# Gate-up epilogue and handover to the seven-product down projection: last feed-forward tile of each chunk split into per-block pieces, with weight-split work on ScalarE, GpSimd and VectorE rescheduled

A Trainium2 kernel in raw Bass, reviewed for correctness before it was run.

## The reference

~~~python
import jax, jax.numpy as jnp
from jax import lax
import numpy as np
D_MODEL = 1024
BATCH = 1
SEQ = 512
DEPTH = 2
DEC_BATCH = 1
DEC_SEQ = 64
PAST_LEN = 512
CHUNK = 64
Q_BLOCK = 128
HEAD_DIM = 64
N_HEADS = (3 * D_MODEL // 4) // HEAD_DIM
MIX_WIDTH = N_HEADS * HEAD_DIM
MEM_WIDTH = D_MODEL // 4
N_MEM_HEADS = MEM_WIDTH // HEAD_DIM
N_MEM = 256
D_FF = -(-8 * D_MODEL // (3 * 256)) * 256
N_FOX = (DEPTH + 1) // 2
N_SB = DEPTH // 2
FOX_IN = 3 * MIX_WIDTH + N_HEADS + MEM_WIDTH
SB_IN = 3 * MIX_WIDTH + MEM_WIDTH
EPS = 1e-6
SCALE = HEAD_DIM ** -0.5
kernel_name = "fox_stickbreak_memory_streaming_step"
def rmsnorm(x, g):
    xf = x.astype(jnp.float32)
    y = xf * lax.rsqrt(jnp.mean(xf * xf, axis=-1, keepdims=True) + EPS)
    return (y * g.astype(jnp.float32)).astype(x.dtype)
def to_blocks(a):
    b, t = a.shape[:2]
    return jnp.moveaxis(a.reshape((b, t // Q_BLOCK, Q_BLOCK) + a.shape[2:]), 1, 0)
def from_blocks(a):
    a = jnp.moveaxis(a, 0, 1)
    return a.reshape((a.shape[0], a.shape[1] * a.shape[2]) + a.shape[3:])
def fox_block(q, k, v, cq, ck, qpos, kpos):
    s = jnp.einsum('bqhd,bkhd->bhqk', q.astype(jnp.float32), k.astype(jnp.float32)) * SCALE
    s = s + jnp.transpose(cq, (0, 2, 1))[..., :, None] - jnp.transpose(ck, (0, 2, 1))[..., None, :]
    mask = kpos[None, :] <= qpos[:, None]
    p = jax.nn.softmax(jnp.where(mask, s, -jnp.inf), axis=-1)
    return jnp.einsum('bhqk,bkhd->bqhd', p.astype(v.dtype), v)
def sb_block(q, k, v, qpos, kpos):
    z = jnp.einsum('bqhd,bkhd->bhqk', q.astype(jnp.float32), k.astype(jnp.float32)) * SCALE
    mask = kpos[None, :] < qpos[:, None]
    u = jnp.where(mask, jax.nn.log_sigmoid(-z), 0.0)
    rest = lax.cumsum(u, axis=3, reverse=True) - u
    a = jnp.where(mask, jnp.exp(jax.nn.log_sigmoid(z) + rest), 0.0)
    return jnp.einsum('bhqk,bkhd->bqhd', a.astype(v.dtype), v)
def mem_attend(qm, mk, mv):
    s = jnp.einsum('bqhd,bmhd->bhqm', qm.astype(jnp.float32), mk.astype(jnp.float32)) * SCALE
    p = jax.nn.softmax(s, axis=-1)
    return jnp.einsum('bhqm,bmhd->bqhd', p.astype(mv.dtype), mv)
def heads(a, n):
    b, t = a.shape[:2]
    return a.reshape(b, t, n, HEAD_DIM)
def fox_mixer(hn, w_in, b_f, past):
    proj = hn @ w_in
    q, k, v, fg, qm = jnp.split(proj, [MIX_WIDTH, 2 * MIX_WIDTH, 3 * MIX_WIDTH, 3 * MIX_WIDTH + N_HEADS], axis=-1)
    q, k, v = heads(q, N_HEADS), heads(k, N_HEADS), heads(v, N_HEADS)
    logf = jax.nn.log_sigmoid((fg + b_f).astype(jnp.float32))
    t = hn.shape[1]
    if past is None:
        c = jnp.cumsum(logf, axis=1)
        pos = jnp.arange(t)
        def body(a):
            qb, cb, pb = a
            return fox_block(qb, k, v, cb, c, pb, pos)
        o = from_blocks(lax.map(body, (to_blocks(q), to_blocks(c), pos.reshape(-1, Q_BLOCK))))
    else:
        pk, pv, plf = past
        p_len = pk.shape[1]
        k_all = jnp.concatenate([pk.astype(k.dtype), k], axis=1)
        v_all = jnp.concatenate([pv.astype(v.dtype), v], axis=1)
        c_all = jnp.cumsum(jnp.concatenate([plf.astype(jnp.float32), logf], axis=1), axis=1)
        o = fox_block(q, k_all, v_all, c_all[:, p_len:], c_all, p_len + jnp.arange(t), jnp.arange(p_len + t))
    return o, heads(qm, N_MEM_HEADS), (k, v, logf)
def sb_mixer(hn, w_in, past):
    proj = hn @ w_in
    q, k, v, qm = jnp.split(proj, [MIX_WIDTH, 2 * MIX_WIDTH, 3 * MIX_WIDTH], axis=-1)
    q, k, v = heads(q, N_HEADS), heads(k, N_HEADS), heads(v, N_HEADS)
    t = hn.shape[1]
    if past is None:
        pos = jnp.arange(t)
        def body(a):
            qb, pb = a
            return sb_block(qb, k, v, pb, pos)
        o = from_blocks(lax.map(body, (to_blocks(q), pos.reshape(-1, Q_BLOCK))))
    else:
        pk, pv = past
        p_len = pk.shape[1]
        k_all = jnp.concatenate([pk.astype(k.dtype), k], axis=1)
        v_all = jnp.concatenate([pv.astype(v.dtype), v], axis=1)
        o = sb_block(q, k_all, v_all, p_len + jnp.arange(t), jnp.arange(p_len + t))
    return o, heads(qm, N_MEM_HEADS), (k, v)
def finish_layer(x, o_mix, qm, mk, mv, w_out, g_ffn, w_gate_up, w_down):
    b, t = x.shape[:2]
    o_mem = mem_attend(qm, mk, mv)
    o = jnp.concatenate([o_mix.reshape(b, t, MIX_WIDTH), o_mem.reshape(b, t, MEM_WIDTH)], axis=-1)
    x = x + o @ w_out
    gate, up = jnp.split(rmsnorm(x, g_ffn) @ w_gate_up, 2, axis=-1)
    return x + (jax.nn.silu(gate) * up) @ w_down
def setup_inputs(seed: int = 0) -> dict:
    key = jax.random.key(seed)
    ks = jax.random.split(key, 24)
    nrm = lambda k, shape, s=1.0: jax.random.normal(k, shape, jnp.float32) * s
    return {
        "x_prompt": nrm(ks[0], (BATCH, SEQ, D_MODEL)),
        "x_sample": nrm(ks[1], (DEC_BATCH, DEC_SEQ, D_MODEL)),
        "mem_prompt": nrm(ks[2], (BATCH, N_MEM, D_MODEL)),
        "cache_fox_k": nrm(ks[3], (N_FOX, DEC_BATCH, PAST_LEN, N_HEADS, HEAD_DIM)),
        "cache_fox_v": nrm(ks[4], (N_FOX, DEC_BATCH, PAST_LEN, N_HEADS, HEAD_DIM)),
        "cache_fox_logf": jax.nn.log_sigmoid(2.0 + nrm(ks[5], (N_FOX, DEC_BATCH, PAST_LEN, N_HEADS))),
        "cache_sb_k": nrm(ks[6], (N_SB, DEC_BATCH, PAST_LEN, N_HEADS, HEAD_DIM)),
        "cache_sb_v": nrm(ks[7], (N_SB, DEC_BATCH, PAST_LEN, N_HEADS, HEAD_DIM)),
        "cache_mem_k": nrm(ks[8], (DEPTH, DEC_BATCH, N_MEM, N_MEM_HEADS, HEAD_DIM)),
        "cache_mem_v": nrm(ks[9], (DEPTH, DEC_BATCH, N_MEM, N_MEM_HEADS, HEAD_DIM)),
        "g_mix": 1.0 + nrm(ks[10], (DEPTH, D_MODEL), 0.02),
        "w_in_fox": nrm(ks[11], (N_FOX, D_MODEL, FOX_IN), D_MODEL ** -0.5),
        "b_f": 2.0 + nrm(ks[12], (N_FOX, N_HEADS), 0.5),
        "w_in_sb": nrm(ks[13], (N_SB, D_MODEL, SB_IN), D_MODEL ** -0.5),
        "g_mem": 1.0 + nrm(ks[14], (DEPTH, D_MODEL), 0.02),
        "w_mem_kv": nrm(ks[15], (DEPTH, D_MODEL, 2 * MEM_WIDTH), D_MODEL ** -0.5),
        "w_out": nrm(ks[16], (DEPTH, MIX_WIDTH + MEM_WIDTH, D_MODEL), (MIX_WIDTH + MEM_WIDTH) ** -0.5),
        "g_ffn": 1.0 + nrm(ks[17], (DEPTH, D_MODEL), 0.02),
        "w_gate_up": nrm(ks[18], (DEPTH, D_MODEL, 2 * D_FF), D_MODEL ** -0.5),
        "w_down": nrm(ks[19], (DEPTH, D_FF, D_MODEL), D_FF ** -0.5),
        "g_final": 1.0 + nrm(ks[20], (D_MODEL,), 0.02),
    }
def reference(x_prompt, x_sample, mem_prompt, cache_fox_k, cache_fox_v, cache_fox_logf, cache_sb_k, cache_sb_v,
              cache_mem_k, cache_mem_v, g_mix, w_in_fox, b_f, w_in_sb, g_mem, w_mem_kv, w_out, g_ffn,
              w_gate_up, w_down, g_final):
    xp, xs = x_prompt, x_sample
    fk_p, fv_p, fl_p, sk_p, sv_p, mk_p_l, mv_p_l = [], [], [], [], [], [], []
    fk_s, fv_s, fl_s, sk_s, sv_s = [], [], [], [], []
    for i in range(DEPTH):
        j = i // 2
        mkv = rmsnorm(mem_prompt, g_mem[i]) @ w_mem_kv[i]
        mk_p, mv_p = jnp.split(mkv, 2, axis=-1)
        mk_p, mv_p = heads(mk_p, N_MEM_HEADS), heads(mv_p, N_MEM_HEADS)
        mk_p_l.append(mk_p)
        mv_p_l.append(mv_p)
        hp = rmsnorm(xp, g_mix[i])
        hs = rmsnorm(xs, g_mix[i])
        if i % 2 == 0:
            op, qmp, (k, v, lf) = fox_mixer(hp, w_in_fox[j], b_f[j], None)
            os_, qms, (k2, v2, lf2) = fox_mixer(hs, w_in_fox[j], b_f[j],
                                                (cache_fox_k[j], cache_fox_v[j], cache_fox_logf[j]))
            fk_p.append(k); fv_p.append(v); fl_p.append(lf)
            fk_s.append(k2); fv_s.append(v2); fl_s.append(lf2)
        else:
            op, qmp, (k, v) = sb_mixer(hp, w_in_sb[j], None)
            os_, qms, (k2, v2) = sb_mixer(hs, w_in_sb[j], (cache_sb_k[j], cache_sb_v[j]))
            sk_p.append(k); sv_p.append(v)
            sk_s.append(k2); sv_s.append(v2)
        xp = finish_layer(xp, op, qmp, mk_p, mv_p, w_out[i], g_ffn[i], w_gate_up[i], w_down[i])
        xs = finish_layer(xs, os_, qms, cache_mem_k[i].astype(xs.dtype), cache_mem_v[i].astype(xs.dtype),
                          w_out[i], g_ffn[i], w_gate_up[i], w_down[i])
    y_prompt = rmsnorm(xp, g_final)
    y_sample = rmsnorm(xs, g_final)
    return (y_prompt, y_sample,
            jnp.stack(fk_p), jnp.stack(fv_p), jnp.stack(fl_p), jnp.stack(sk_p), jnp.stack(sv_p),
            jnp.stack(mk_p_l), jnp.stack(mv_p_l),
            jnp.stack(fk_s), jnp.stack(fv_s), jnp.stack(fl_s), jnp.stack(sk_s), jnp.stack(sv_s))
_drawn_inputs = setup_inputs
def setup_inputs(seed=0):
    import zlib
    import numpy as np
    out = dict(_drawn_inputs(seed))
    spreads = {}
    factors = {'g_mem': 2.76, 'g_ffn': 2.871, 'g_final': 8.632, 'cache_sb_k': 8.0, 'cache_sb_v': 3.172}
    for name, (base, spread) in spreads.items():
        noise = np.random.default_rng([zlib.crc32(name.encode()), seed]).standard_normal(out[name].shape)
        drawn = base * np.exp(spread * noise) if base else spread * noise
        out[name] = __import__('jax').numpy.asarray(drawn.astype(out[name].dtype))
    for name, factor in factors.items():
        out[name] = (out[name] * factor).astype(out[name].dtype)
    return out
~~~

## The kernel before

This version passed the check below.

Parts that the change does not touch are left out, as marked.

~~~python
from contextlib import ExitStack
import concourse.bass as bass
import concourse.mybir as mybir
import numpy as np
from concourse.alu_op_type import AluOpType as ALU
F32 = mybir.dt.float32
F32R = mybir.dt.float32r
BF16 = mybir.dt.bfloat16
ACT = mybir.ActivationFunctionType
AX = mybir.AxisListType.X
P = 128
D_MODEL = 1024
SEQ = 512
DEC = 64
PAST = 512
DEPTH = 2
HD = 64
HEADS = 12
N_MEM = 256
MEM_HEADS = 4
D_FF = 2816
EPS = 1e-6
SCALE = HD ** -0.5
BIG = 1e30
TOK = DEC + SEQ
HALF = TOK // 2
KT = D_MODEL // P
FT = D_FF // P
PAIRS = HEADS // 2
MEM_PAIRS = MEM_HEADS // 2
QT = SEQ // P
MB = N_MEM // P
KEYS_S = PAST + DEC
SLAB = KT * P
IN_TILES = 2 + 3 * PAIRS
OUT_TILES = KT
GU_TILES = 2 * FT
CHUNKS = (6, 8, 8)
CHUNK0 = (0, 6, 14)
OUT_PAIRS = KT // 2
PRODUCTS = 7
CHUNK_PRODUCTS = OUT_PAIRS * PRODUCTS
LAYER_PRODUCTS = len(CHUNKS) * CHUNK_PRODUCTS
RING = 3
QCOLS = 4 * P
MKV_TILES = 4
MKV_SLABS = DEPTH * MKV_TILES
LAYER_TILES = IN_TILES + OUT_TILES + GU_TILES
LAYER_SLABS = IN_TILES + OUT_TILES + GU_TILES
ATTNS = MEM_PAIRS + PAIRS
UNITS = 2 * QT + 1
C_ID, C_MEAN, C_FOX, C_FOXS, C_SBN, C_SBNS, C_END = 0, 128, 256, 384, 448, 576, 640
SPARE = range(2, MKV_SLABS)
X_BESIDE = ((), (), (0, 1), (2,), (3,), (4,), (5,), (6, 7))
POOL_OUT = (0, 3)
# ... lines 56 to 58 left out
def build(nc, x_t, mem_t, w_mkv, w_in, w_f, w_out, w_gu, w_dn, gains, b_f, ck, cv, clf, cmk, cmv,
# ... lines 60 to 62 left out
    def sb(name, shape, dt=F32, stack=ctx):
        return stack.enter_context(nc.sbuf_tensor(name, shape, dt))
# ... lines 65 to 132 left out
    psum = lambda name, shape: ctx.enter_context(nc.psum_tensor(name, shape, F32))
# ... lines 134 to 137 left out
    sem = lambda name: ctx.enter_context(nc.semaphore(name))
# ... lines 139 to 183 left out
    cum_made = sem("cum_made")
    clf_in = sem("clf_in")
    lf_stored = sem("lf_stored")
    cum_out = sem("cum_out")
    gated = sem("gated")
    silu_made = sem("silu_made")
    prod_made = sem("prod_made")
    fhi_made = sem("fhi_made")
    flo_made = sem("flo_made")
    d_in = [sem(f"d_in{i}") for i in range(3)]
    sums_made = sem("sums_made")
    dhi_made = sem("dhi_made")
    dlo_made = sem("dlo_made")
    d_done = sem("d_done")
    x_added = sem("x_added")
    x_gained = sem("x_gained")
    y_made = sem("y_made")
    y_made_pool = sem("y_made_pool")
    y_stored = sem("y_stored")
    cum_dram = nc.dram_tensor("cum_dram", (HEADS, PAST + TOK), F32).ap()
    ident = cst[:, C_ID:C_ID + P]
    mean = cst[:, C_MEAN:C_MEAN + P]
    def raw(s, par, cols=SLAB):
        return spare[s - 2] if isinstance(s, int) and s in SPARE else w_raw[:, par, 0:cols]
    def halves(tile):
        return tile.rearrange("p (h c) -> p h c", h=2)
    def layer_slab(layer):
        return MKV_SLABS + layer * LAYER_SLABS
    def gu_slab(layer):
        return layer_slab(layer) + IN_TILES + OUT_TILES
    def layer_tile(layer):
        return MKV_SLABS + layer * LAYER_TILES
    LAYER_USE = [2, 8 + ATTNS * UNITS, 12 + 2 * ATTNS * UNITS]
    def attn_use(layer, a):
        return LAYER_USE[layer] + (4 if layer == 0 else 2) + a * UNITS
    MEM_ROUNDS = 2 * QT + 1
    PAIR_ROUNDS = 1 + 2 * QT + 2
    LAYER_ROUNDS = MEM_PAIRS * MEM_ROUNDS + PAIRS * PAIR_ROUNDS
    class Call:
        def __init__(self, layer, half, par, mem=False, tiles=(), spread=(0,) * UNITS, fill=0):
            self.layer, self.par, self.mem = layer, par, mem
            self.a = a = half * 2 + par
            self.last = isinstance(a, int) and a == ATTNS - 1
            self.stick = layer == 1 and not mem
            self.pair = None if mem else a - MEM_PAIRS
            self.o_tile = PAIRS + a if mem else a - MEM_PAIRS
# ... lines 230 to 253 left out
        def parts(self, u):
            w = self.width(u)
            if w > 512:
                return [(score[:, self.buf(u), 0:PAST], slice(0, PAST)), (out_ps[:, 0:DEC], slice(PAST, w))]
            return [(score[:, self.buf(u), 0:w], slice(0, w))]
        def width(self, u):
            if u == 2 * QT:
# ... lines 261 to 264 left out
    def calls(eng, layer, call):
# ... lines 266 to 270 left out
        pair0 = pair(1, 0, 5)
        last = Call(layer, ATTNS // 2 - 1, 1, False, [(IN_TILES, "o"), (IN_TILES + 1, "o")],
                    (0, 1, 2, 1, 1, 0, 0, 1, 1) + (1,) * 7)
        call(mem0, None, mem1)
        call(mem1, mem0, pair0)
        call(pair0, mem1, pair(1, 1, 8))
        with eng.Fori(0, (PAIRS - 2) // 2) as i:
            odd, even = pair(i + 1, 1, 8, i), pair(i + 2, 0, 11, i)
            call(odd, pair(i + 1, 0, 5, i), even)
            call(even, odd, pair(i + 2, 1, 14, i))
        call(last, pair(ATTNS // 2 - 1, 0, 5), None)
    def f_tile(j):
        chunk = max(c for c in range(len(CHUNKS)) if CHUNK0[c] <= j)
        i, odd = divmod(j - CHUNK0[chunk], 2)
        return CHUNK0[chunk] + odd * (CHUNKS[chunk] // 2) + i
    def d_pair(layer, chunk, m):
        return (layer * len(CHUNKS) + chunk) * OUT_PAIRS + m
    def d_weight(pair, r):
        return (d_raw[:, 0, :], d_sum[:, 0, :], d_sum[:, 1, :], d_raw[:, 3 - pair % 2, :],
                d_sum[:, 0, :], d_sum[:, 1, :], d_raw[:, 2 + pair % 2, :])[r]
    F_OF = (0, 1, 4, 2, 5, 3, 6)
    ADD_TO = ((0, 0), (1, 1), (0, 1), (0, 0), (1, 1), (0, 1), (1, 0))
    def d_bank(pair, r):
        if r % 2 == 0:
            return score[:, pair % 2, 0:HALF]
        return turned[:, 0:HALF] if r == 3 else out_ps[:, 0:HALF]
    block = ctx.enter_context(nc.Block())
    @block.sync
    def _(sp):
        def slab(s, par, src, cols=SLAB):
            if isinstance(s, int) and s in SPARE:
                sp.dma_start(raw(s, par), src).then_inc(spare_in[s - 2], 16)
                return
            at_least(sp, wlo_made, s - 7 if isinstance(s, int) and s < 10 else s - 1)
            sp.dma_start(w_raw[:, par, 0:cols], src).then_inc(w_arrived[par], 16)
        def cache(layer, half, par, mem):
            c = Call(layer, half, par, mem)
# ... lines 308 to 340 left out
        for layer in range(DEPTH):
# ... lines 342 to 345 left out
            if layer:
                sp.wait_ge(d_done, LAYER_PRODUCTS * layer)
            else:
                sp.wait_ge(wlo_made, MKV_SLABS)
# ... lines 350 to 369 left out
            def blocks(chunk, m):
# ... lines 371 to 373 left out
                if pair:
                    sp.wait_ge(dlo_made, (pair - 1) * PRODUCTS + 1)
                    sp.wait_ge(sums_made, (pair - 1) * 4 + 3)
                sp.dma_start(d_raw[:, 0:2, 0:cols],
                             w_dn[layer, 2 * m:2 * m + 2, :, first].rearrange("a p c -> p a c")).then_inc(d_in[0], 16)
                if pair:
                    sp.wait_ge(dlo_made, (pair - 1) * PRODUCTS + 4)
                    sp.wait_ge(sums_made, (pair - 1) * 4 + 4)
                sp.dma_start(d_raw[:, 2 + pair % 2, 0:cols], w_dn[layer, 2 * m + 1, :, second]) \
                    .then_inc(d_in[1 + pair % 2], 16)
                if pair:
                    sp.wait_ge(dlo_made, (pair - 1) * PRODUCTS + 7)
                sp.dma_start(d_raw[:, 3 - pair % 2, 0:cols], w_dn[layer, 2 * m, :, second]) \
                    .then_inc(d_in[2 - pair % 2], 16)
            for t in range(2):
                gate_up(t)
            for chunk, count in enumerate(CHUNKS):
# ... lines 391 to 393 left out
                if chunk == 0:
                    sp.wait_ge(slab_done, gu_slab(layer))
                    sp.wait_ge(kv_stored, 32 * PAIRS * (layer + 1))
                blocks(chunk, 0)
# ... lines 398 to 417 left out
    def _(pool):
        def low(s, par, cols=SLAB):
            pool.wait_ge(whi_made, s + 1)
            pool.tensor_tensor(w_lo[par][:, 0:cols], raw(s, par, cols),
                               w_hi[par][:, 0:cols].bitcast(F32), ALU.subtract).then_inc(wlo_made, 1)
        def add_square(norm, m):
            if m:
# ... lines 425 to 429 left out
        def zero_rows(layer):
# ... lines 431 to 433 left out
            for n, tile in enumerate(tiles):
                pool.memset(tile, 0.0).then_inc(zeroed, 1)
                pool.wait_ge(zeroed, len(tiles) * layer + n + 1)
        for n in range(2):
            tiles = slice(n * KT // 2, (n + 1) * KT // 2)
# ... lines 439 to 450 left out
        for layer in range(DEPTH):
# ... lines 452 to 454 left out
            else:
                pool.wait_ge(d_done, LAYER_PRODUCTS * layer)
            zero_rows(layer)
            with pool.Fori(1, IN_TILES // 2) as i:
# ... lines 459 to 470 left out
            def sums(chunk, m):
# ... lines 472 to 474 left out
                def first():
                    if pair:
                        pool.wait_ge(dlo_made, (pair - 1) * PRODUCTS + 5)
                    pool.wait_ge(d_in[0], 16 * (pair + 1))
                    pool.wait_ge(d_in[1 + pair % 2], 16 * (pair + 1))
                    pool.tensor_tensor(one, a21, a22, ALU.add).then_inc(sums_made, 1)
                def second():
                    if pair:
                        pool.wait_ge(dlo_made, (pair - 1) * PRODUCTS + 6)
                    pool.wait_ge(sums_made, pair * 4 + 1)
                    pool.tensor_tensor(two, one, a11, ALU.subtract).then_inc(sums_made, 1)
                def third():
                    pool.wait_ge(dlo_made, pair * PRODUCTS + 2)
                    pool.wait_ge(sums_made, pair * 4 + 2)
                    pool.tensor_tensor(one, a11, a21, ALU.subtract).then_inc(sums_made, 1)
                def fourth():
                    pool.wait_ge(dlo_made, pair * PRODUCTS + 3)
                    pool.wait_ge(d_in[2 - pair % 2], 16 * (pair + 1))
                    pool.tensor_tensor(two, a12, two, ALU.subtract).then_inc(sums_made, 1)
                return first, second, third, fourth
            for chunk, count in enumerate(CHUNKS):
                ahead = 2 * (CHUNK0[chunk] + count)
                nxt = [t for t in range(ahead, ahead + 2) if t < GU_TILES or layer < DEPTH - 1]
                first, second, third, fourth = sums(chunk, 0)
                for t in range(2 * CHUNK0[chunk] + 2, ahead):
                    if t == ahead - 1:
                        first()
                        second()
                    low(gu_slab(layer) + t, t % 2)
                third()
                for t in nxt[0:1]:
                    low(gu_slab(layer) + t, t % 2)
                fourth()
                for t in nxt[1:2]:
                    low(gu_slab(layer) + t, t % 2)
                for m in range(1, OUT_PAIRS):
                    for made in sums(chunk, m):
                        made()
                    if chunk == len(CHUNKS) - 1:
                        for n in range(2 * m - 2, 2 * m):
                            add_square(2 * layer + 2, n)
            for n in range(KT - 2, KT):
                if n < KT - 1 or layer < DEPTH - 1:
                    add_square(2 * layer + 2, n)
        for k in POOL_OUT:
            pool.wait_ge(rstd_made, 2 * DEPTH + 2)
            pool.wait_ge(x_gained, POOL_OUT.index(k) + 1)
            pool.tensor_tensor(x[:, k, :], x[:, k, :], rstd[:, :], ALU.mult).then_inc(y_made_pool, 1)
    @block.tensor
    def _(pe):
        def passes(par, k, hi, lo, tpar, first, last):
            width = hi.shape[-1]
            cuts = ((0, HALF), (HALF, TOK)) if width == TOK else ((0, width),)
            parts = ((w_hi, hi), (w_hi, lo), (w_lo, hi))
            for n, (w, a) in enumerate(parts):
                for h, (c0, c1) in enumerate(cuts):
                    mm = pe.matmul(acc[:, tpar, h, 0:c1 - c0], w[par][:, k * P:(k + 1) * P], a[:, c0:c1],
                                   start=first and n == 0, stop=last and n == 2)
            return mm
        def begin(s, t):
            pe.wait_ge(wlo_made, s + 1)
            at_least(pe, acc_free, t - 1)
        def product(s, t, par, tpar, hi, lo, kts=KT, k0=0, first=True, last=True, before=None):
            begin(s, t)
            for k in range(kts):
                if before is not None:
                    before(k0 + k)
                mm = passes(par, k, hi[:, k0 + k, :], lo[:, k0 + k, :], tpar,
                            first and k == 0, last and k == kts - 1)
            mm.then_inc(slab_done, 1)
        def norm_sum(norm, use):
            pe.wait_ge(sq_added, (KT - 1) * (norm + 1))
# ... lines 547 to 557 left out
        for s in range(MKV_SLABS):
            layer = s // MKV_TILES
            product(s, s, s % 2, s % 2, m_hi[layer], m_lo[layer],
                    before=lambda k: pe.wait_ge(m_lo_made, KT * layer + k + 1))
            if s == 1:
                pe.wait_ge(const_in, 16)
# ... lines 564 to 621 left out
        def values_sample(c):
# ... lines 623 to 632 left out
            mm.then_inc(out_ready, 1)
        def attention(c, prev, nxt):
            done = [0]
            def fill(pieces):
                for g in range(done[0], done[0] + pieces):
# ... lines 638 to 646 left out
                    else:
                        mm = passes(slot, k, xg_hi[:, k, :], xg_lo[:, k, :], slot, k == 0, k == KT - 1)
                        if k == KT - 1:
                            mm.then_inc(slab_done, 1)
                done[0] += pieces
            if prev is None:
# ... lines 653 to 676 left out
            if nxt is None:
# ... lines 678 to 686 left out
                for n in range(2):
                    passes(n, PAIRS - 1, o_hi[:, PAIRS - 1, :], o_lo[:, PAIRS - 1, :], n, False, True) \
                        .then_inc(slab_done, 1)
                    if n == 0:
                        fill(2)
        for layer in range(DEPTH):
            s0, t0 = layer_slab(layer), layer_tile(layer)
            product(s0, t0, 0, 0, xg_hi, xg_lo,
                    before=lambda k: pe.wait_ge(xlo_made, KT * 2 * layer + k + 1))
            if layer == 0:
                turn_mem(MKV_SLABS - 1)
# ... lines 698 to 722 left out
            with pe.Fori(1, OUT_TILES // 2) as i:
                for j in range(2):
                    product(i * 2 + (so + j), i * 2 + (to + j), j, j, o_hi, o_lo)
            sg, tg = so + OUT_TILES, to + OUT_TILES
            product(sg, tg, 0, 0, xg_hi, xg_lo,
                    before=lambda k: pe.wait_ge(xlo_made, KT * (2 * layer + 1) + k + 1))
            norm_sum(2 * layer + 1, attn_use(layer, ATTNS))
            for j in range(1, 4):
                product(sg + j, tg + j, j % 2, j % 2, xg_hi, xg_lo)
            def down(chunk, m):
                pair, kts = d_pair(layer, chunk, m), CHUNKS[chunk] // 2
                for r in range(PRODUCTS):
                    n = pair * PRODUCTS + r
                    bank, f = d_bank(pair, r), F_OF[r]
                    pe.wait_ge(dlo_made, n + 1)
                    if r == 0:
                        at_least(pe, x_added, (pair - 1) * PRODUCTS)
                    elif r == 1:
                        at_least(pe, x_added, (pair - 1) * PRODUCTS + 6)
                    elif r == 2:
                        pe.wait_ge(x_added, pair * PRODUCTS + 1)
                    elif r == 4:
                        pe.wait_ge(x_added, pair * PRODUCTS + 3)
                    elif r == 6:
                        pe.wait_ge(x_added, pair * PRODUCTS + 5)
                    for k in range(kts):
                        if m == 0 and r in (0, 2):
                            pe.wait_ge(flo_made, layer * FT + CHUNK0[chunk] + 2 * k + (1 if r == 0 else 2))
                        hi, lo = (w[:, n % RING, k * P:(k + 1) * P] for w in (d_hi, d_lo))
                        for q, (w, a) in enumerate(((hi, f_hi), (hi, f_lo), (lo, f_hi))):
                            mm = pe.matmul(bank, w, a[:, f, k, :], start=(k == 0 and q == 0 and r in (0, 1, 3)),
                                           stop=(k == kts - 1 and q == 2), skip_group_check=True)
                    mm.then_inc(d_done, 1)
            for chunk, count in enumerate(CHUNKS):
                first, last = max(1, CHUNK0[chunk] // 2), (CHUNK0[chunk] + count) // 2
                with pe.Fori(first, last) as i:
                    for j in range(4):
                        product(i * 4 + (sg + j), i * 4 + (tg + j), j % 2, j % 2, xg_hi, xg_lo)
                if chunk == 0:
                    pe.wait_ge(score_free, attn_use(layer, ATTNS) + 2)
                    pe.wait_ge(turned_free, 2 * DEPTH + 1 + (layer + 1) * LAYER_ROUNDS)
                for m in range(OUT_PAIRS):
                    down(chunk, m)
# ... lines 766 to 768 left out
        for h in range(2):
            cols = slice(h * HALF, (h + 1) * HALF)
            pe.matmul(score[:, h, 0:HALF], mean, sumsq[:, cols], start=True, stop=False)
            pe.matmul(score[:, h, 0:HALF], mean, work_c[:, (KT - 1) % 2, cols],
                      start=False, stop=True).then_inc(score_ready, 1)
    @block.scalar
    def _(act):
        def high(s, par, cols=SLAB):
            if isinstance(s, int) and s in SPARE:
                act.wait_ge(spare_in[s - 2], 16)
            else:
                act.wait_ge(w_arrived[par], 16 if isinstance(s, int) and s < 2 else (s - par) * 8 - 32)
            at_least(act, slab_done, s - 1)
            act.activation(w_hi[par][:, 0:cols], raw(s, par, cols), ACT.Copy).then_inc(whi_made, 1)
        def factor(use, width=TOK):
            act.wait_ge(score_ready, use + 2)
            out = rstd[:, 0:width]
            act.activation(halves(out), score[:, :, 0:width // 2], ACT.Ln, bias=eps[:, :]).then_inc(score_free, 2)
            act.drain()
            act.activation(out, out, ACT.Exp, scale=-0.5).then_inc(rstd_made, 1)
        def split_x(norm, m, g):
            if norm % 2:
                act.wait_ge(x_new, KT * (norm // 2) + m + 1)
            elif norm:
                last = d_pair(norm // 2 - 1, len(CHUNKS) - 1, m // 2)
                act.wait_ge(x_added, last * PRODUCTS + 6 + m % 2)
            if g is not None:
                act.activation(xg_hi[:, m, :], x[:, m, :], ACT.Copy,
# ... lines 797 to 821 left out
        for s in range(MKV_SLABS):
# ... lines 823 to 833 left out
            if s == 6:
                act.wait_ge(wf_in, 32)
                act.activation(wf_hi[:, :], wf_raw[:, :], ACT.Copy).then_inc(wf_hi_made, 1)
            for m in X_BESIDE[s]:
                split_x(0, m, 0)
        act.wait_ge(const_in, 16)
        act.activation(ident_b[:, :], ident, ACT.Copy)
        act.activation(mask_b[:, :], cst[:, C_SBN:C_END], ACT.Copy).then_inc(masks_made, 1)
        copy_mem(MKV_SLABS - 1)
        def softplus(c, u):
# ... lines 844 to 852 left out
        def exponential(c, u):
            b, w = c.buf(u), c.width(u)
            act.wait_ge(exp_in, c.unit + (u + 1))
            if c.stick:
                act.activation(work_b[:, b, 0:w], work_a[:, b, 0:w], ACT.Exp).then_inc(probs_ready, 1)
            else:
                act.activation(work_b[:, b, 0:w], work_a[:, b, 0:w], ACT.Exp, bias=least[:, b:b + 1],
                               scale=-1.0, accum_out=total[:, b:b + 1]).then_inc(exp_out, 1)
        def copy_round(n, out, src):
            act.wait_ge(turned_ready, n + 1)
            act.activation(out, src, ACT.Copy).then_inc(turned_free, 1)
        def copy_turned(c, u):
            n = c.width(u) // P
# ... lines 866 to 876 left out
        def out_high(c, n):
# ... lines 878 to 886 left out
            last.then_inc(out_hi, 1)
        def attention(c, prev, nxt):
            if prev is None and c.stick:
                softplus(c, 0)
# ... lines 891 to 922 left out
        for layer in range(DEPTH):
# ... lines 924 to 937 left out
            if layer == 0:
                act.wait_ge(turned_ready, 2 * DEPTH + 1)
                act.activation(cq[:, :, :], turned[:, 0:QT * HEADS].rearrange("p (i h) -> p i h", i=QT),
                               ACT.Copy)
                for hd in range(2):
                    rows = slice(hd * HD, (hd + 1) * HD)
                    last = act.activation(cq_s[rows, :],
                                          turned[rows, QT * HEADS + hd:(QT + 1) * HEADS:2], ACT.Copy)
                last.then_inc(turned_free, 1)
                act.wait_ge(mem_stored, 16 * MKV_SLABS)
            calls(act, layer, attention)
            for m in range(OUT_TILES):
                if m < OUT_TILES - 1:
                    high(s0 + IN_TILES + m + 2, m % 2)
                split_x(2 * layer + 1, m, 4 + layer)
            high(s0 + IN_TILES + OUT_TILES + 1, 1)
            sg = gu_slab(layer)
            def gate_up(j):
                n = j + (layer * FT + 1)
                more = j < FT - 1 or layer < DEPTH - 1
                if more:
                    high(j * 2 + (sg + 2), 0)
                if j == 0:
                    factor(attn_use(layer, ATTNS))
                act.wait_ge(gated, n)
                act.activation(work_b[:, 0, :], work_a[:, 0, :], ACT.Silu).then_inc(silu_made, 1)
                if more:
                    high(j * 2 + (sg + 3), 1)
                act.wait_ge(prod_made, n)
                chunk = max(c for c in range(len(CHUNKS)) if CHUNK0[c] <= j)
                i, odd = divmod(j - CHUNK0[chunk], 2)
                if i == 0 and not odd:
                    at_least(act, d_done, d_pair(layer, chunk, 0) * PRODUCTS)
                own = slice(2, PRODUCTS) if odd else slice(0, 2)
                src = f_new[:, 3:8, :] if odd else f_new[:, 0:2, :]
                act.activation(f_hi[:, own, i, :], src, ACT.Copy).then_inc(fhi_made, 1)
            def d_high(chunk, p):
                m, r = divmod(p, PRODUCTS)
                pair, cols = d_pair(layer, chunk, m), CHUNKS[chunk] * HD
                n = pair * PRODUCTS + r
                at_least(act, d_done, n - RING + 1)
                if r == 0:
                    act.wait_ge(d_in[0], 16 * (pair + 1))
                elif r == 3:
                    act.wait_ge(d_in[2 - pair % 2], 16 * (pair + 1))
                elif r == 6:
                    act.wait_ge(d_in[1 + pair % 2], 16 * (pair + 1))
                else:
                    act.wait_ge(sums_made, pair * 4 + (1, 2, 0, 3, 4)[r - 1])
                act.activation(d_hi[:, n % RING, 0:cols], d_weight(pair, r)[:, 0:cols], ACT.Copy) \
                    .then_inc(dhi_made, 1)
            def split_new(m):
                split_x(2 * layer + 2, m, 1 if layer == 0 else None)
                if layer == DEPTH - 1 and m in POOL_OUT:
                    act.drain()
                    act.activation(x[:, m, :], x[:, m, :], ACT.Copy,
                                   scale=gain[:, 6 * KT + m:6 * KT + m + 1]).then_inc(x_gained, 1)
            act.wait_ge(kv_stored, 32 * PAIRS * (layer + 1))
            for chunk, count in enumerate(CHUNKS):
                for j in range(CHUNK0[chunk], CHUNK0[chunk] + count):
                    if j == CHUNK0[chunk] + count - 1:
                        for p in range(RING):
                            d_high(chunk, p)
                    gate_up(j)
                if chunk == len(CHUNKS) - 1:
                    act.preload_act_table_set("natural_log_exp_and_others")
                for p in range(CHUNK_PRODUCTS):
                    if p + RING < CHUNK_PRODUCTS:
                        d_high(chunk, p + RING)
                    m, r = divmod(p, PRODUCTS)
                    if chunk == len(CHUNKS) - 1:
                        if r == 6:
                            split_new(2 * m)
                        elif r == 0 and m:
                            split_new(2 * m - 1)
                if chunk == len(CHUNKS) - 1:
                    split_new(KT - 1)
        factor(LAYER_USE[DEPTH])
    @block.vector
    def _(dve):
        def x_low(norm, m, g):
            dve.wait_ge(xhi_made, KT * norm + m + 1)
            dve.scalar_tensor_tensor(out=xg_lo[:, m, :], in0=x[:, m, :],
                                     scalar=gain[:, g * KT + m:g * KT + m + 1],
                                     in1=xg_hi[:, m, :].bitcast(F32), op0=ALU.mult,
                                     op1=ALU.subtract).then_inc(xlo_made, 1)
        def mem_low(layer, ks):
            for k in ks:
                dve.wait_ge(m_hi_made, layer * KT + k + 1)
                c = (2 + layer) * KT + k
                dve.scalar_tensor_tensor(out=m_lo[layer][:, k, :], in0=m_raw[:, k, :], scalar=gain[:, c:c + 1],
                                         in1=m_hi[layer][:, k, :].bitcast(F32), op0=ALU.mult,
                                         op1=ALU.subtract).then_inc(m_lo_made, 1)
        dve.memset(eps[:, :], EPS).then_inc(eps_set, 1)
        def low(s):
            dve.wait_ge(whi_made, s + 1)
            dve.tensor_tensor(w_lo[s % 2][:, :], raw(s, s % 2), w_hi[s % 2][:, :].bitcast(F32),
                              ALU.subtract).then_inc(wlo_made, 1)
        low(0)
        dve.wait_ge(gain_in, 16)
# ... lines 1038 to 1043 left out
        for s in range(MKV_SLABS):
            layer, c = divmod(s, MKV_TILES)
            dve.wait_ge(slab_done, s + 1)
            out = mk[:, layer, c, :] if c < 2 else mvt[:, 2 * layer + c - 2, :]
            dve.tensor_tensor(out, acc[:, s % 2, 0, 0:N_MEM], rstd[:, 0:N_MEM], ALU.mult) \
# ... lines 1049 to 1057 left out
        for m in X_BESIDE[MKV_SLABS - 1]:
            x_low(0, m, 0)
        def tile_out(slab, tpar, outs):
            dve.wait_ge(slab_done, slab + 1)
            for out, rows, scale in outs:
                src = acc[rows, tpar, :, 0:HALF]
# ... lines 1064 to 1069 left out
        def queries(slab, tpar, par, scale):
            dve.wait_ge(slab_done, slab + 1)
            for hd in range(2):
                rows, cols = slice(hd * HD, (hd + 1) * HD), slice(hd * DEC, (hd + 1) * DEC)
# ... lines 1074 to 1118 left out
        def normalize(c, u):
# ... lines 1120 to 1123 left out
            dve.tensor_scalar(work_b[:, b, 0:w], work_b[:, b, 0:w], inv[:, b:b + 1], None,
                              ALU.mult).then_inc(probs_ready, 1)
        def out_low(c, n):
            dve.wait_ge(out_hi, c.out + (n + 1))
# ... lines 1128 to 1137 left out
        def fill_out(c, n):
# ... lines 1139 to 1152 left out
            dve.sem_inc(acc_free, 1)
        def attention(c, prev, nxt):
            if prev is None:
                front(c, 0)
# ... lines 1157 to 1175 left out
        for layer in range(DEPTH):
# ... lines 1177 to 1181 left out
            if layer == 0:
# ... lines 1183 to 1194 left out
                for c0, c1 in ((0, KEYS_S), (KEYS_S, PAST + TOK)):
                    dve.tensor_tensor_scan(cum[:, c0:c1], lf[:, c0:c1], lf[:, c0:c1], 0.0,
                                           ALU.add, ALU.bypass)
                dve.drain()
                dve.tensor_copy(dup[:, 0:DEC], cum[:, PAST:KEYS_S])
                dve.tensor_copy(dup[:, DEC:P], cum[:, PAST:KEYS_S]).then_inc(cum_made, 1)
            queries(s0 + 1, 1, 1, -SCALE).then_inc(qkv_ready, 1)
            dve.drain()
            dve.sem_inc(acc_free, 1)
            if layer == 0:
                dve.wait_ge(turned_free, 2 * DEPTH + 1)
            calls(dve, layer, attention)
            def residual(slab, m):
                dve.wait_ge(slab_done, slab + 1)
                dve.tensor_tensor(halves(x[:, m, :]), acc[:, m % 2, :, 0:HALF], halves(x[:, m, :]),
                                  ALU.add).then_inc(x_new, 1)
                dve.drain()
                dve.sem_inc(acc_free, 1)
            for m in range(OUT_TILES):
                residual(s0 + IN_TILES + m, m)
                if m == 0:
                    low(s0 + IN_TILES + 2)
                x_low(2 * layer + 1, m, 4 + layer)
            sg = gu_slab(layer)
            dve.wait_ge(rstd_made, 2 * layer + 3)
            def gate_up(j):
                n = layer * FT + 1
                chunk = max(c for c in range(len(CHUNKS)) if CHUNK0[c] <= j)
                i, odd = divmod(j - CHUNK0[chunk], 2)
                tile_out(j * 2 + sg, 0, [(work_a[:, 0, :], slice(0, P), None)]).then_inc(gated, 1)
                dve.drain()
                dve.sem_inc(acc_free, 1)
                tile_out(j * 2 + (sg + 1), 1, [(work_c[:, 0, :], slice(0, P), None)])
                dve.drain()
                dve.sem_inc(acc_free, 1)
                dve.wait_ge(silu_made, j + n)
                new = lambda c0, c1: f_new[:, c0:c1, :]
                prod = f_new[:, 3:5, :] if odd else f_new[:, 0:3:2, :]
                dve.tensor_tensor(prod, halves(work_c[:, 0, :]), halves(work_b[:, 0, :]), ALU.mult)
                dve.drain()
                if odd:
                    own, src = slice(2, PRODUCTS), new(3, 8)
                    dve.tensor_tensor(new(5, 7), new(4, 5).to_broadcast([P, 2, HALF]), new(1, 3), ALU.subtract)
                    dve.drain()
                    dve.tensor_tensor(new(7, 8), new(3, 4), new(5, 6), ALU.subtract).then_inc(prod_made, 1)
                else:
                    own, src = slice(0, 2), new(0, 2)
                    dve.tensor_tensor(new(1, 2), new(2, 3), new(0, 1), ALU.subtract).then_inc(prod_made, 1)
                dve.wait_ge(fhi_made, j + n)
                dve.tensor_tensor(f_lo[:, own, i, :], src, f_hi[:, own, i, :].bitcast(F32), ALU.subtract) \
                    .then_inc(flo_made, 1)
            def d_low(chunk, p):
                m, r = divmod(p, PRODUCTS)
                pair, cols = d_pair(layer, chunk, m), CHUNKS[chunk] * HD
                n = pair * PRODUCTS + r
                dve.wait_ge(dhi_made, n + 1)
                dve.tensor_tensor(d_lo[:, n % RING, 0:cols], d_weight(pair, r)[:, 0:cols],
                                  d_hi[:, n % RING, 0:cols].bitcast(F32), ALU.subtract).then_inc(dlo_made, 1)
            def d_add(chunk, p):
                m, r = divmod(p, PRODUCTS)
                pair = d_pair(layer, chunk, m)
                a, h = ADD_TO[r]
                out = x[:, 2 * m + a, h * HALF:(h + 1) * HALF]
                dve.wait_ge(d_done, pair * PRODUCTS + r + 1)
                dve.tensor_tensor(out, d_bank(pair, r), out, ALU.add).then_inc(x_added, 1)
            dve.wait_ge(kv_stored, 32 * PAIRS * (layer + 1))
            for chunk, count in enumerate(CHUNKS):
                for j in range(CHUNK0[chunk], CHUNK0[chunk] + count):
                    if j == CHUNK0[chunk] + count - 1:
                        for p in range(RING):
                            d_low(chunk, p)
                    gate_up(j)
                for p in range(CHUNK_PRODUCTS):
                    d_add(chunk, p)
                    if p + RING < CHUNK_PRODUCTS:
                        d_low(chunk, p + RING)
                    m, r = divmod(p, PRODUCTS)
                    if chunk == len(CHUNKS) - 1 and layer < DEPTH - 1 and m and r < 2:
                        x_low(2 * layer + 2, 2 * m - 2 + r, 1)
                if chunk == len(CHUNKS) - 1 and layer < DEPTH - 1:
                    for n in range(KT - 2, KT):
                        x_low(2 * layer + 2, n, 1)
        dve.wait_ge(rstd_made, 2 * DEPTH + 2)
        for k in (k for k in range(KT) if k not in POOL_OUT):
            dve.scalar_tensor_tensor(out=x[:, k, :], in0=x[:, k, :],
                                     scalar=gain[:, 6 * KT + k:6 * KT + k + 1], in1=rstd[:, :],
                                     op0=ALU.mult, op1=ALU.mult).then_inc(y_made, 1)
    ctx.close()
def _tiles(w, kt=KT):
    rows, cols = w.shape
    return np.ascontiguousarray(
        w.reshape(kt, P, cols // P, P).transpose(2, 1, 0, 3).reshape(cols // P, P, kt * P))
def _feature_major(a):
    return np.ascontiguousarray(a.T.reshape(-1, P, a.shape[0]).transpose(1, 0, 2))
# ... lines 1289 to 1299 left out
def kernel(x_prompt, x_sample, mem_prompt, cache_fox_k, cache_fox_v, cache_fox_logf, cache_sb_k,
# ... lines 1301 to 1304 left out
    A = np.asarray
    W = HEADS * HD
# ... lines 1307 to 1349 left out
    args = {n: nc.dram_tensor("in_" + n, a.shape, F32, kind="ExternalInput").ap() for n, a in arrays.items()}
    args |= {n: nc.dram_tensor("out_" + n, s, F32, kind="ExternalOutput").ap() for n, s in outs.items()}
# ... lines 1352 to 1368 left out
~~~

## The change

The change shortens the gap between a chunk's last gate-up tile and its seven-product down projection. The last odd tile's five derived blocks are made, rounded and split one at a time in product order, so TensorE can start on the blocks that are ready while the rest are still being computed. The up tile is multiplied straight out of PSUM by `silu * rstd`, which drops the copy through `work_c`. The low splits of the next chunk's first two slabs, the high split of the second, and the next layer's first six `x_low` calls move to later points in the product stream.

~~~diff
--- before.py
+++ after.py
@@ -195,8 +195,11 @@
     dhi_made = sem("dhi_made")
     dlo_made = sem("dlo_made")
     d_done = sem("d_done")
     x_added = sem("x_added")
+    tail_new = sem("tail_new")
+    tail_hi = sem("tail_hi")
+    tail_lo = sem("tail_lo")
     x_gained = sem("x_gained")
     y_made = sem("y_made")
     y_made_pool = sem("y_made_pool")
     y_stored = sem("y_stored")
@@ -282,8 +285,11 @@
     def f_tile(j):
         chunk = max(c for c in range(len(CHUNKS)) if CHUNK0[c] <= j)
         i, odd = divmod(j - CHUNK0[chunk], 2)
         return CHUNK0[chunk] + odd * (CHUNKS[chunk] // 2) + i
+    def tail(layer, chunk):
+        return (layer * len(CHUNKS) + chunk) * 5
+    TAIL = ((5, 4), (3, 2), (6, 5), (4, 3), (7, 6))
     def d_pair(layer, chunk, m):
         return (layer * len(CHUNKS) + chunk) * OUT_PAIRS + m
     def d_weight(pair, r):
         return (d_raw[:, 0, :], d_sum[:, 0, :], d_sum[:, 1, :], d_raw[:, 3 - pair % 2, :],
@@ -501,16 +507,14 @@
                         first()
                         second()
                     low(gu_slab(layer) + t, t % 2)
                 third()
-                for t in nxt[0:1]:
-                    low(gu_slab(layer) + t, t % 2)
                 fourth()
-                for t in nxt[1:2]:
-                    low(gu_slab(layer) + t, t % 2)
                 for m in range(1, OUT_PAIRS):
                     for made in sums(chunk, m):
                         made()
+                    for t in nxt[m - 1:m]:
+                        low(gu_slab(layer) + t, t % 2)
                     if chunk == len(CHUNKS) - 1:
                         for n in range(2 * m - 2, 2 * m):
                             add_square(2 * layer + 2, n)
             for n in range(KT - 2, KT):
@@ -745,10 +749,12 @@
                         pe.wait_ge(x_added, pair * PRODUCTS + 3)
                     elif r == 6:
                         pe.wait_ge(x_added, pair * PRODUCTS + 5)
                     for k in range(kts):
-                        if m == 0 and r in (0, 2):
-                            pe.wait_ge(flo_made, layer * FT + CHUNK0[chunk] + 2 * k + (1 if r == 0 else 2))
+                        if m == 0 and r == 0:
+                            pe.wait_ge(flo_made, layer * FT + CHUNK0[chunk] + 2 * k + 1)
+                        if m == 0 and r > 1 and k == kts - 1:
+                            pe.wait_ge(tail_lo, tail(layer, chunk) + r - 1)
                         hi, lo = (w[:, n % RING, k * P:(k + 1) * P] for w in (d_hi, d_lo))
                         for q, (w, a) in enumerate(((hi, f_hi), (hi, f_lo), (lo, f_hi))):
                             mm = pe.matmul(bank, w, a[:, f, k, :], start=(k == 0 and q == 0 and r in (0, 1, 3)),
                                            stop=(k == kts - 1 and q == 2), skip_group_check=True)
@@ -960,18 +966,23 @@
                 if j == 0:
                     factor(attn_use(layer, ATTNS))
                 act.wait_ge(gated, n)
                 act.activation(work_b[:, 0, :], work_a[:, 0, :], ACT.Silu).then_inc(silu_made, 1)
-                if more:
-                    high(j * 2 + (sg + 3), 1)
-                act.wait_ge(prod_made, n)
                 chunk = max(c for c in range(len(CHUNKS)) if CHUNK0[c] <= j)
                 i, odd = divmod(j - CHUNK0[chunk], 2)
+                if j == CHUNK0[chunk] + CHUNKS[chunk] - 1:
+                    return
+                high(j * 2 + (sg + 3), 1)
+                act.wait_ge(prod_made, n - chunk - layer * len(CHUNKS))
                 if i == 0 and not odd:
                     at_least(act, d_done, d_pair(layer, chunk, 0) * PRODUCTS)
                 own = slice(2, PRODUCTS) if odd else slice(0, 2)
                 src = f_new[:, 3:8, :] if odd else f_new[:, 0:2, :]
                 act.activation(f_hi[:, own, i, :], src, ACT.Copy).then_inc(fhi_made, 1)
+            def tail_high(chunk, b):
+                src, own = TAIL[b]
+                act.wait_ge(tail_new, tail(layer, chunk) + b + 1)
+                act.activation(f_hi[:, own, CHUNKS[chunk] // 2 - 1, :], f_new[:, src, :], ACT.Copy)                     .then_inc(tail_hi, 1)
             def d_high(chunk, p):
                 m, r = divmod(p, PRODUCTS)
                 pair, cols = d_pair(layer, chunk, m), CHUNKS[chunk] * HD
                 n = pair * PRODUCTS + r
@@ -1000,11 +1011,17 @@
                             d_high(chunk, p)
                     gate_up(j)
                 if chunk == len(CHUNKS) - 1:
                     act.preload_act_table_set("natural_log_exp_and_others")
+                tail_high(chunk, 0)
+                tail_high(chunk, 1)
                 for p in range(CHUNK_PRODUCTS):
                     if p + RING < CHUNK_PRODUCTS:
                         d_high(chunk, p + RING)
+                    if p < 3:
+                        tail_high(chunk, p + 2)
+                    if p == PRODUCTS and (chunk < len(CHUNKS) - 1 or layer < DEPTH - 1):
+                        high(sg + 2 * (CHUNK0[chunk] + count) + 1, 1)
                     m, r = divmod(p, PRODUCTS)
                     if chunk == len(CHUNKS) - 1:
                         if r == 6:
                             split_new(2 * m)
@@ -1220,30 +1237,50 @@
             def gate_up(j):
                 n = layer * FT + 1
                 chunk = max(c for c in range(len(CHUNKS)) if CHUNK0[c] <= j)
                 i, odd = divmod(j - CHUNK0[chunk], 2)
+                if i == 0 and not odd and chunk + layer:
+                    dve.wait_ge(d_done, d_pair(layer, chunk, 0) * PRODUCTS)
                 tile_out(j * 2 + sg, 0, [(work_a[:, 0, :], slice(0, P), None)]).then_inc(gated, 1)
                 dve.drain()
                 dve.sem_inc(acc_free, 1)
-                tile_out(j * 2 + (sg + 1), 1, [(work_c[:, 0, :], slice(0, P), None)])
+                dve.wait_ge(silu_made, j + n)
+                dve.tensor_tensor(work_b[:, 0, :], work_b[:, 0, :], rstd[:, :], ALU.mult)
+                dve.drain()
+                dve.wait_ge(slab_done, j * 2 + (sg + 2))
+                new = lambda c0, c1: f_new[:, c0:c1, :]
+                if j == CHUNK0[chunk] + CHUNKS[chunk] - 1:
+                    dve.tensor_tensor(f_new[:, 4, :], acc[:, 1, 1, 0:HALF], work_b[:, 0, HALF:], ALU.mult)
+                    dve.drain()
+                    dve.tensor_tensor(f_new[:, 5, :], f_new[:, 4, :], f_new[:, 1, :], ALU.subtract)                         .then_inc(tail_new, 1)
+                    dve.tensor_tensor(f_new[:, 3, :], acc[:, 1, 0, 0:HALF], work_b[:, 0, 0:HALF], ALU.mult)                         .then_inc(tail_new, 1)
+                    dve.drain()
+                    dve.sem_inc(acc_free, 1)
+                    dve.sem_inc(flo_made, 1)
+                    return
+                prod = f_new[:, 3:5, :] if odd else f_new[:, 0:3:2, :]
+                dve.tensor_tensor(prod, acc[:, 1, :, 0:HALF], halves(work_b[:, 0, :]), ALU.mult)
                 dve.drain()
                 dve.sem_inc(acc_free, 1)
-                dve.wait_ge(silu_made, j + n)
-                new = lambda c0, c1: f_new[:, c0:c1, :]
-                prod = f_new[:, 3:5, :] if odd else f_new[:, 0:3:2, :]
-                dve.tensor_tensor(prod, halves(work_c[:, 0, :]), halves(work_b[:, 0, :]), ALU.mult)
-                dve.drain()
                 if odd:
                     own, src = slice(2, PRODUCTS), new(3, 8)
                     dve.tensor_tensor(new(5, 7), new(4, 5).to_broadcast([P, 2, HALF]), new(1, 3), ALU.subtract)
                     dve.drain()
                     dve.tensor_tensor(new(7, 8), new(3, 4), new(5, 6), ALU.subtract).then_inc(prod_made, 1)
                 else:
                     own, src = slice(0, 2), new(0, 2)
                     dve.tensor_tensor(new(1, 2), new(2, 3), new(0, 1), ALU.subtract).then_inc(prod_made, 1)
-                dve.wait_ge(fhi_made, j + n)
-                dve.tensor_tensor(f_lo[:, own, i, :], src, f_hi[:, own, i, :].bitcast(F32), ALU.subtract) \
-                    .then_inc(flo_made, 1)
+                dve.wait_ge(fhi_made, j + n - chunk - layer * len(CHUNKS))
+                dve.tensor_tensor(f_lo[:, own, i, :], src, f_hi[:, own, i, :].bitcast(F32), ALU.subtract)                     .then_inc(flo_made, 1)
+            def tail_block(chunk, b):
+                out, one, two = (6, 4, 2) if b == 2 else (7, 3, 5)
+                dve.tensor_tensor(f_new[:, out, :], f_new[:, one, :], f_new[:, two, :], ALU.subtract)                     .then_inc(tail_new, 2 if b == 2 else 1)
+            def tail_low(chunk, b):
+                src, own = TAIL[b]
+                at = CHUNKS[chunk] // 2 - 1
+                dve.wait_ge(tail_hi, tail(layer, chunk) + b + 1)
+                dve.tensor_tensor(f_lo[:, own, at, :], f_new[:, src, :], f_hi[:, own, at, :].bitcast(F32),
+                                  ALU.subtract).then_inc(tail_lo, 1)
             def d_low(chunk, p):
                 m, r = divmod(p, PRODUCTS)
                 pair, cols = d_pair(layer, chunk, m), CHUNKS[chunk] * HD
                 n = pair * PRODUCTS + r
@@ -1263,15 +1300,26 @@
                     if j == CHUNK0[chunk] + count - 1:
                         for p in range(RING):
                             d_low(chunk, p)
                     gate_up(j)
+                tail_low(chunk, 0)
                 for p in range(CHUNK_PRODUCTS):
+                    m, r = divmod(p, PRODUCTS)
                     d_add(chunk, p)
+                    if p == 0:
+                        tail_low(chunk, 1)
+                        tail_block(chunk, 2)
+                    elif p == 1:
+                        tail_low(chunk, 2)
+                    elif p == 2:
+                        tail_low(chunk, 3)
+                        tail_block(chunk, 4)
+                    elif p == 3:
+                        tail_low(chunk, 4)
                     if p + RING < CHUNK_PRODUCTS:
                         d_low(chunk, p + RING)
-                    m, r = divmod(p, PRODUCTS)
-                    if chunk == len(CHUNKS) - 1 and layer < DEPTH - 1 and m and r < 2:
-                        x_low(2 * layer + 2, 2 * m - 2 + r, 1)
+                    if chunk == len(CHUNKS) - 1 and layer < DEPTH - 1 and m and r in (2, 5):
+                        x_low(2 * layer + 2, 2 * m - 2 + r // 5, 1)
                 if chunk == len(CHUNKS) - 1 and layer < DEPTH - 1:
                     for n in range(KT - 2, KT):
                         x_low(2 * layer + 2, n, 1)
         dve.wait_ge(rstd_made, 2 * DEPTH + 2)
~~~

## The check

The check is the build for the chip, then a run in the instruction-level simulator with its race detector on. The run must end, and the outputs must be finite and agree with the reference within bounds. The ways it can end:

A. it passes
B. a data race: two accesses to the same memory (SBUF, PSUM or DRAM) that nothing orders, a PSUM bank conflict among them
C. a semaphore race: a wait that different increments can meet, or an increment or clear that is not ordered with a wait and can change what the wait sees
D. deadlock or hang: instructions wait on each other for ever, whether the build finds the cycle, the simulator stops, or the run times out
E. NaN or inf turns up in an output or on the way
F. wrong values: finite, but they differ from the reference by more than the check allows
G. a read of memory that was never written or still holds another tile's data, or an access out of bounds
H. the build refuses the kernel: no space, an operand or instruction that the hardware rules do not allow, or a check of the builder such as low-precision accumulation
I. the chip stops the program with an error

## The review, before the run

**Block mapping.** Odd tiles fill slots 3..7 of `f_new` into f indices 2..6. `F_OF` gives products r=2..6 the f indices 4, 2, 5, 3, 6. `TAIL = ((5, 4), (3, 2), (6, 5), (4, 3), (7, 6))` lists exactly those, in that order. The arithmetic matches the old code: slot 5 = 4−1, slot 6 = 4−2, slot 7 = 3−5. `acc[:, 1, 1]` pairs with `work_b[:, 0, HALF:]` for slot 4, and half 0 pairs for slot 3.

**`tail_new`, `tail_hi`, `tail_lo`.** There are five per chunk, with base `(layer*3+chunk)*5`.
- `tail_new` goes 1 (slot 5), 2 (slot 3), 4 (`tail_block(2)` adds 2, since slot 4 is already drained), 5. ACT waits for 1..5 in that order.
- `tail_hi` and `tail_lo` rise by one per block. PE waits `tail + r - 1`, so r=2 needs 1 and r=6 needs 5.
- Each semaphore has one incrementing engine, in order.

**`fhi_made`, `prod_made`, `flo_made`.** The tail tile no longer increments the first two. Up to tile j the count is `layer*19 + j + 1 - chunk`, equal to `j + n - chunk - layer*len(CHUNKS)`. `flo_made` stays at 22 per layer through `dve.sem_inc(flo_made, 1)`, which follows a drain. PE's r=0 wait at k=kts−1 asks for `CHUNK0+count-1`. That covers every earlier odd tile, so dropping the r=2 wait for k<kts−1 is sound.

**Cycle across DVE, ACT and PE (the place that deserves the least trust).**
- `tail_low(0)` needs only `tail_high(0)`.
- `d_add(0)` needs r=0, which has no tail dependence. `tail_low(1)` follows, then `tail_block(2)`.
- ACT runs `d_high(3)` (needs `d_done` of r=0), then `tail_high(2)`.
- `d_add(1)` needs r=1, also free of the tail. `d_add(2)` needs r=2, hence `tail_lo` 1 and `x_added` 1, both done.
- `tail_low(3)` and `tail_block(4)` precede `d_add(3)`, which needs `tail_lo` 2. r=4..6 need 3..5, and these are issued by p=3.
- No wait points forward.

**Deferred slab.** `high(sg + 2*(CHUNK0+count) + 1, 1)` at p=7 is the old `j*2+sg+3` for the last j, with the same guard. `whi_made` stays in slab order. Pool's two `low` calls now follow `sums(1)` and `sums(2)`; `sums(2)` needs `d_low` up to p=16, which does not depend on them. SP must not wait on those lows before `blocks(chunk, 1)`. Its loop is partly hidden, but the two initial loads and Pool's `2*CHUNK0+2 .. ahead+2` range imply that only `ahead` and `ahead+1` are prefetched. Those two need the lows of `ahead-2` and `ahead-1`.

**`work_b`.** ACT writes Silu, DVE waits `silu_made`, scales in place and drains, and then the product reads it. The next Silu waits `gated`, whose increment comes from a later DVE instruction after a drain. `work_a` is overwritten only after `silu_made`.

**`acc`.** There are two `acc_free` increments per j as before, the second after the drained product or tail reads. Each DVE instruction takes only one PSUM input. PE is then on the `score`, `out_ps` and `turned` banks or on the other parity.

**`f_new` reuse.** DVE waits `fhi_made` or `tail_hi` before overwriting what ACT reads. Same-engine read-after-write pairs have a drain, or a round trip through ACT.

**`f_hi` and `f_lo` reuse across chunks.** ACT keeps its `d_done` wait at the first tile. DVE has waited the same value in `d_add(27)` and again explicitly.

**`x_low`.** r=2 and r=5 map to `2m-2` and `2m-1`, each after the matching `split_new` at ACT p=7m−1 and 7m. The last two follow the loop, so `xlo_made` is unchanged in count and order. ACT's square handshake with Pool stays ahead of these points.

**Numerics and build.** `acc*(silu*rstd)` replaces `(acc*rstd)*silu`, which changes only fp32 rounding. Shapes are [P,288] in the tail, [P,2,288] for `prod` and [P,576] for the scaled `work_b`. Three more semaphores should fit. The tail uses `Copy`, so the preloaded table set serves it; the Trainium skill's "ScalarE: Activation LUTs" says such cheap functions are in every set.

Chances: A 86%, B 4%, C 2%, D 4%, E 0.5%, F 2%, G 0.5%, H 1%, I 0%.

Forecast: A

## The result

The version passed the check. It also gave the right result on a Trainium2 chip.

## Which parts matter

Each of these was run through the same check:

- the change without its part at lines 749 to 969 (from `if m == 0 and r in (0, 2):`) of the kernel before: deadlocked ("DeadlockException: Deadlock detected! / simulate(): machine quiescent with 20 timeline(s) still parked — deadlock: /   core 0 I-13160: parked on SemWait { wait: SyncWait { sync_type: semaphore, id: 172, ant_name: Some("tail_hi"), wait_mode: sem_ge_imm, wait_value: Some(1), wait_reg: None }, receive_overhead_ns: 7 }")
- the change without its part at lines 1227 to 1273 (from `tile_out(j * 2 + (sg + 1), 1, [(work_c[:, 0, :], slice(0, P), None)])`) of the kernel before: deadlocked ("DeadlockException: Deadlock detected! / simulate(): machine quiescent with 54 timeline(s) still parked — deadlock: /   core 0 I-13140: parked on SemWait { wait: SyncWait { sync_type: semaphore, id: 161, ant_name: Some("fhi_made"), wait_mode: sem_ge_imm, wait_value: Some(6), wait_reg: None }, receive_overhead_ns: 7 }")

## Why

**Counts at the shortened tail.** The last tile of each chunk no longer raises `prod_made` or `fhi_made`. Layer 0, chunk 0 has tiles 0 to 5, so both counters stand at 5 when tile 5 is reached. The new waits subtract `chunk + layer * len(CHUNKS)` so that each asks for what really arrives. The two partial runs both stop at this place, though each takes out more than the counts.

- Without the PE and ACT part, ACT's old `act.wait_ge(prod_made, n)` is back, with n = 6 at tile 5. In ACT's order that wait stands before `tail_high(chunk, 0)`. In VectorE's order, `tail_low(chunk, 0)` stands before the next `gate_up`, which holds the next `prod_made` increment. VectorE parks on `tail_hi` at 1, as the tool printed. ACT's own wait is not in the printed line and is inferred from the count.
- Without the VectorE part, the old `dve.wait_ge(fhi_made, j + n)` asks for 6 at tile 5, as printed. ACT returns from that tile without raising `fhi_made`. ACT's next increment is in the next chunk's `gate_up`, after `tail_high(chunk, 0)`, which waits for a `tail_new` that nobody raises in that variant.

**`flo_made` stays at 22 per layer.** `dve.sem_inc(flo_made, 1)` stands in for the tail tile. PE's r = 0 wait in chunk 1 of layer 0 reaches 6 + 2·3 + 1 = 13. Increments up to tile 12 are 6 + 7 = 13. Without that line there would be 12, and VectorE would be held at `d_add` before chunk 2 could supply another: a deadlock (not run).

**Dropping the r = 2 wait for earlier k.** The last k of r = 0 asks for `CHUNK0 + count - 1`, which covers every tile before the tail, odd ones included. The tail's blocks are guarded by `pe.wait_ge(tail_lo, tail(layer, chunk) + r - 1)` at `k == kts - 1`, the index that `tail_low` writes. `TAIL` lists f indices 4, 2, 5, 3, 6, which is `F_OF` for r = 2 to 6. A swapped pair would let PE read a block before its low part was written (not run).

**`tail_new` by two.** Slot 4 is ready early, but its turn comes fourth, so `tail_block(2)` adds 2. With 1 the counter would stop at 3. ACT's `tail_high(chunk, 3)` waits for 4, VectorE's `tail_low(chunk, 3)` waits for ACT, and `tail_block(chunk, 4)` stands behind it: a deadlock (not run).

**The interleaved loop.** `d_add` at p = 0 and p = 1 needs r = 0 and r = 1, which use no tail block. Each later product's block is issued before the `d_add` that waits for that product. An ordering with every `tail_low` call after `d_add` at p = 2 would close a cycle (not run).

**Same-engine reads on VectorE.** Slot 4 is followed by `dve.drain()` before slot 5 reads it. A drain follows slot 3 before `tail_block(4)` reads slots 3 and 5. The same drain precedes `sem_inc(acc_free, 1)`, so PE cannot overwrite the up tile in `acc` during the tail's reads.

**What is not settled.** Both partial runs stop at the first tail of layer 0. They say nothing separate about GpSimd's later `low` calls, ACT's delayed `high` at `p == PRODUCTS`, the moved `x_low` calls or the added `dve.wait_ge(d_done, ...)`. By count that last wait repeats what the previous chunk's last `d_add` already waited for. SP's ordering is partly omitted. Only the runs of the full version cover these.

## On a chip

The version gave the right result on a Trainium2 chip, so that question was answered for the run made; how stable the result is over many runs was not shown. The code's release of the accumulator rests on `dve.drain()` before `dve.sem_inc(acc_free, 1)`. The Trainium skill's page "PSUM — Partial Sum Buffer" supports most of this: a sequencer-only increment does not show completion, while a drain waits until the engine is idle, and two engines on one bank and quadrant at once raise a hardware error. The page puts the increment on the drain itself; this code puts it on the instruction after the drain.

## The review in hindsight

The forecast was right. What decided it was counting rather than plausibility: "The tail tile no longer increments the first two", followed by the closed formula `j + n - chunk - layer*len(CHUNKS)`. The second partial run prints such a total, 6 where 5 arrive; in the first the same total is inferred for ACT's wait. The trace of VectorE, ACT and PE product by product ("No wait points forward") closed another way to hang, and 4% on D was a fair residue.

The named place of least trust was the cycle through the tail semaphores. The partial runs point at the renumbered counters beside it, which the review had already closed by arithmetic.

Two closures carry less weight than the rest. SP's order of loads was argued from what the printed code implies, and the square handshake between ACT and GpSimd was stated with no line quoted; parts of both are left out of the printed code. The review flagged this for SP but stated the handshake flatly.

## What to carry to other kernels

When one trip of a loop is made to skip an increment, recount every wait on that semaphore, on both sides, as a formula over trips and check it at the first skipped trip and at trips after it. The two partial runs both hung at the first skipped trip, where one engine kept the old total; the second also left `tail_new` without any increment. When a batch is split into pieces handed between engines, write out each engine's order and check that no wait needs an increment standing later behind that same wait.
